# A change to a kernel

A Trainium2 kernel in Tile. Each change is traced through the code before it is run; then its result is given, and at the end why.

## The inputs

From the reference program:

~~~python
D_MODEL = 1024
BATCH = 1
SEQ = 512
DEPTH = 2
GRID_W = 64
CTX_LEN = 256
HEAD_DIM = 128
ROPE_THETA = 10000.0
EPS = 1e-6
NEG_INF = -1e30
RET_HEADS = 4
RET_DK = HEAD_DIM
RET_DV = HEAD_DIM
RET_WIDTH = RET_HEADS * RET_DV
RET_CHUNK = 128
ATT_Q_HEADS = 4
ATT_KV_HEADS = 2
ATT_GROUP = ATT_Q_HEADS // ATT_KV_HEADS
ATT_WIDTH = ATT_Q_HEADS * HEAD_DIM
ATT_KV_WIDTH = ATT_KV_HEADS * HEAD_DIM
WINDOW = 128
ATT_BLOCK = 128
EVEN_SPLITS = (RET_WIDTH, 2 * RET_WIDTH, 3 * RET_WIDTH, 4 * RET_WIDTH, 4 * RET_WIDTH + ATT_WIDTH, 4 * RET_WIDTH + ATT_WIDTH + ATT_KV_WIDTH)
EVEN_IN = 4 * RET_WIDTH + ATT_WIDTH + 2 * ATT_KV_WIDTH
EVEN_OUT = RET_WIDTH + ATT_WIDTH
HG_DK = 128
HG_HEADS = D_MODEL // HG_DK
HG_DV = D_MODEL // HG_HEADS
HG_FWIDTH = HG_HEADS * HG_DK
HG_VWIDTH = HG_HEADS * HG_DV
HG_CHUNK = 16
ODD_SPLITS = (HG_FWIDTH, 2 * HG_FWIDTH, 3 * HG_FWIDTH, 3 * HG_FWIDTH + HG_VWIDTH)
ODD_IN = 3 * HG_FWIDTH + 2 * HG_VWIDTH
MOE_GROUPS = 4
MOE_TOP_K = 2
~~~

The reference program's inputs, by name, type and shape:

~~~text
x: float32 [1, 512, 1024]
c: float32 [1, 1024]
ctx: float32 [1, 256, 1024]
c_ctx: float32 [1024]
ada_w: float32 [2, 1024, 6144]
ada_b: float32 [2, 6144]
norm_w: float32 [2, 2, 1024]
final_norm_w: float32 [1024]
ev_w_in: float32 [1, 1024, 3072]
ev_w_out: float32 [1, 1024, 1024]
ret_decay_raw: float32 [1, 2, 4]
att_sink: float32 [1, 4]
od_w_in: float32 [1, 1024, 5120]
od_w_out: float32 [1, 1024, 1024]
hg_lb_logits: float32 [2, 1024]
hg_norm_w: float32 [1, 128]
moe_wg: float32 [2, 1024, 4]
moe_bg: float32 [2, 4]
moe_we: float32 [2, 4, 1024, 8]
moe_be: float32 [2, 4, 8]
moe_w1: float32 [2, 32, 1024, 512]
moe_w3: float32 [2, 32, 1024, 512]
moe_w2: float32 [2, 32, 512, 1024]
~~~

## The kernel

This version passes the check below. Parts that the changes do not touch are left out, as marked.

~~~python
import math
from contextlib import ExitStack
import numpy as np
import concourse.bass as bass
import concourse.tile as tile
from concourse import mybir
F32 = mybir.dt.float32
F16 = mybir.dt.float16
BF = mybir.dt.bfloat16
I32 = mybir.dt.int32
AF = mybir.ActivationFunctionType
ALU = mybir.AluOpType
AX = mybir.AxisListType
PSUM = bass.MemoryType.PSUM
DRAM = bass.MemoryType.DRAM
D = 1024
NCTX = 256
NX = 512
NT = 768
SCALE = 128 ** -0.5
EPS = 1e-6
NE = 32
CAP = 96
NOV = 16
NCOL = NE + NOV
BIG = 1.0e6
WS = 2.0 ** 10
HS = 2.0 ** 5
YS = (2.0 ** 4, 2.0 ** 2)
UN = 1.0 / (WS * HS)
QS = 2.0 ** 4
PS = 2.0 ** 10
CONST_COLS = {}
def const_arrays():
    out = {}
    def put(group, name, a):
        a = np.asarray(a, np.float32)
        parts = out.setdefault(group, [])
        CONST_COLS[name] = (group, sum(p.shape[1] for p in parts), a.shape[1])
        parts.append(a)
    p = np.arange(128)
    rows = lambda a: np.tile(np.asarray(a)[None, :], (128, 1))
# ... lines 43 to 51 left out
    col = np.tile(np.arange(64, dtype=np.float32), 8)
# ... lines 53 to 68 left out
CONSTS = const_arrays()
class Kern:
    def __init__(s, ctx, tc, A):
        s.tc, s.nc, s.A, s.ctx = tc, tc.nc, A, ctx
        s.dbg = {k[4:]: v for k, v in A.items() if k.startswith("dbg_")}
        s.tog = 0
    def dump(s, name, view_out, tile_ap):
        if name in s.dbg:
            s.nc.gpsimd.dma_start(view_out(s.dbg[name]), tile_ap)
    def copy(s, out, in_, scale=None):
        s.tog ^= 1
        if s.tog:
            s.nc.scalar.activation(out, in_, AF.Copy, scale=1.0 if scale is None else scale)
        elif scale is None:
            s.nc.vector.tensor_copy(out, in_)
        else:
            s.nc.vector.tensor_scalar(out, in_, scale, None, op0=ALU.mult)
    def pool(s, name, bufs=1, side=None, psum=False):
        kw = dict(space=PSUM) if psum else {}
        return s.tc.tile_pool(name=name, bufs=bufs, side=side, reuse_waits="tile", **kw)
    def wtile(s, name):
        s.wn += 1
        r = s.rings[s.wn % len(s.rings)]
        return r.tile([128, 2048], F32, tag="w", name=name)
# ... lines 93 to 105 left out
    def wsplit(s, views, shape, pool, name="ws", raw=None, v=None, late=False):
# ... lines 107 to 109 left out
        hi = pool.tile([128, 2048], F16, tag=name + "h", name=name + "h").rearrange("p (a b) -> p a b", a=a)
        lo = pool.tile([128, 2048], F16, tag=name + "l", name=name + "l").rearrange("p (a b) -> p a b", a=a)
# ... lines 112 to 118 left out
    def mm(s, ps, lhsT, rhs, first, last):
        return s.nc.tensor.matmul(ps, lhsT, rhs, start=first, stop=last)
    def pace(s, ins, after, wait=True):
        cl = mybir.DependencyClass.Sync if wait else mybir.DependencyClass.NoSync
        s.tc.add_manual_dep(ins.ins, after.ins.name, mybir.DependencyInfo(cl, mybir.DependencyReason.DATA), reason="pace")
    def mm3(s, ps, L, R, f, first, last):
        fl, fr = f
        s.mm(ps, fl(L[0]), fr(R[0]), first, False)
        s.mm(ps, fl(L[0]), fr(R[1]), False, False)
        return s.mm(ps, fl(L[1]), fr(R[0]), False, last)
    def build(s):
        nc, tc, A, ctx = s.nc, s.tc, s.A, s.ctx
        s.const = ctx.enter_context(s.pool("const"))
        s.rings = [ctx.enter_context(s.pool("ring", bufs=4, side="right"))]
        s.wn = 0
        s.dram = ctx.enter_context(tc.tile_pool(name="dram", bufs=1, space=DRAM))
        s.small = ctx.enter_context(s.pool("small", bufs=3))
        s.xres = s.dram.tile([NT, D], F32, name="xres")
        s.xmid = [s.dram.tile([NT, D], F32, name=f"xmid{i}") for i in range(2)]
        s.h2d = [s.dram.tile([NT, D], F32, name=f"h2d{i}") for i in range(2)]
        s.yd = [s.dram.tile([2 * NT, D], F32, name=f"yd{i}") for i in range(2)]
        s.modd = [[s.dram.tile([8, 512], F32, name=f"modd{l}_{g}") for g in range(3)] for l in range(2)]
# ... lines 141 to 147 left out
    def cload(s, group, pool, q):
        n = CONSTS[group].shape[1]
        t = pool.tile([128, n], F32, name="c" + group)
        q.dma_start(t, s.A[group])
        for k, (g, o, w) in CONST_COLS.items():
            if g == group:
                s.C[k] = t[:, o:o + w]
    def consts(s, ps):
# ... lines 156 to 158 left out
        s.mhalf = s.const.tile([128, 8], F32, name="mhalf")
        nc.gpsimd.memset(s.mhalf, -0.5)
        rows = s.adap.tile([128, 128], F32, name="vrows")
# ... lines 162 to 170 left out
        s.vfm = s.const.tile([128, 128], F32, name="vfm")
        t = ps.tile([128, 512], F32, tag="g", name="vps")
        nc.tensor.transpose(t[:, :128], rows, s.ident)
        nc.vector.tensor_copy(s.vfm, t[:, :128])
        s.cT = s.adap.tile([128, 8, 2, 16], F32, name="cT")
        sc = s.adap.tile([128, 16], F32, name="silc")
# ... lines 177 to 180 left out
    def ada(s, l, g, ps):
        nc, A = s.nc, s.A
        def rows(dst, src, n):
            for j in range(n):
                nc.gpsimd.dma_start(dst[32 * j:32 * j + 32], src[:, j * 512:(j + 1) * 512].to_broadcast([32, 512]))
        ab = s.adap.tile([128, 512], F32, name="adab")
        rows(ab, A["ada_b"][l:l + 1, 2048 * g:2048 * g + 2048], 4)
        if g == 2:
            nb = s.adap.tile([128, 512], F32, name="adan")
            rows(nb, A["norm_w"][l, 1:2], 2)
        pt = ps.tile([128, 512], F32, tag="a", name="adaps")
# ... lines 192 to 197 left out
        m = s.adap.tile([128, 512], F32, name="modr")
        nc.vector.tensor_tensor(m, pt, ab, op=ALU.add)
        if g == 0:
            t = ps.tile([128, 512], F32, tag="a", name="modt")
            for cb in range(4):
                nc.tensor.transpose(t[:, cb * 128:(cb + 1) * 128], m[:, cb * 128:(cb + 1) * 128], s.ident)
            fm = s.const.tile([128, 2, 2, 8], F32, name=f"modfm{l}")
            tv = t.rearrange("p (cb part j r) -> p part j cb r", cb=4, part=2, j=2)
            nw = s.small.tile([128, 8], F32, name="nwh", bufs=1)
# ... lines 207 to 214 left out
        else:
# ... lines 216 to 218 left out
            t = ps.tile([128, 512], F32, tag="a", name="modt")
# ... lines 220 to 222 left out
            s.modr[l][g] = s.const.tile([128, 2 - l, 8], F32, name=f"modr{l}{g}")
# ... lines 224 to 226 left out
    def ada_half(s, hf, ps):
        nc, A = s.nc, s.A
        ab = s.adap.tile([128, 512], F32, tag=("adab", "adan")[hf], name="adah")
# ... lines 230 to 233 left out
        pt = ps.tile([128, 512], F32, tag="a", name="adaps")
# ... lines 235 to 244 left out
        m = s.adap.tile([128, 512], F32, tag="modr", name="modh")
        nc.vector.tensor_tensor(m, pt, ab, op=ALU.add)
        t = ps.tile([128, 512], F32, tag="a", name="modt")
        for cb in range(4):
            s.ada_end = nc.tensor.transpose(t[:, cb * 128:(cb + 1) * 128], m[:, cb * 128:(cb + 1) * 128], s.ident)
        if hf == 0:
            s.modfm[0] = s.const.tile([128, 2, 2, 8], F32, name="modfm0")
            s.nwh = s.small.tile([128, 8], F32, name="nwh", bufs=1)
# ... lines 253 to 255 left out
        u = s.small.tile([128, 2, 4, 2], F32, name="adau", bufs=2)
# ... lines 257 to 263 left out
    def ada_steps(s, ps, groups):
        for l, g in groups:
            yield from s.ada(l, g, ps)
    def mod_bc(s, l, part, st, pool, tag, q=None):
        t = pool.tile([128, D], F32, tag=tag, name=tag, bufs=1)
        g, pp = divmod(part, 2)
        src = s.modd[l][g].rearrange("(j st) n -> st j n", st=2)[st:st + 1, 2 * pp:2 * pp + 2]
        (q or s.nc.gpsimd).dma_start(t.rearrange("p (j n) -> p j n", j=2), src.to_broadcast([128, 2, 512]))
        return t
    def rstd(s, xt, junk, eng=None):
        nc = s.nc
        ss = s.small.tile([128, 1], F32, name="ss", bufs=4)
        nc.scalar.activation(junk, xt, AF.Square, accum_out=ss)
        v = s.small.tile([128, 1], F32, name="vv", bufs=4)
        (eng or nc.vector).tensor_scalar(v, ss, 1.0 / D, EPS, op0=ALU.mult, op1=ALU.add)
        r = s.small.tile([128, 1], F32, name="rr", bufs=4)
        nc.gpsimd.tensor_tensor(r, v, s.mhalf[:, 0:1], op=ALU.pow)
        return r
    def transpose8(s, dst, src, ps, tag):
        for hf in range(2):
            t = ps.tile([128, 512], F32, tag=tag, name="tp")
            for c in range(4):
                k = hf * 4 + c
                s.nc.tensor.transpose(t[:, c * 128:(c + 1) * 128], src[:, k * 128:(k + 1) * 128], s.ident)
            s.copy(dst(hf), t.rearrange("p (c n) -> p c n", c=4))
    def modulate(s, l, xn, hT, ks):
        nc = s.nc
        fm = s.modfm[l]
        for st, c0, c1 in ((0, NCTX, NT), (1, 0, NCTX)):
            for k in ks:
                sc, sh = fm[:, 1, st, k:k + 1], fm[:, 0, st, k:k + 1]
                nc.scalar.activation(hT[0][:, k, c0:c1], xn[:, k, c0:c1], AF.Identity, scale=sc, bias=sh)
                nc.vector.tensor_scalar(xn[:, k, c0:c1], xn[:, k, c0:c1], sc, sh, op0=ALU.mult, op1=ALU.add)
                nc.vector.tensor_tensor(hT[1][:, k, c0:c1], xn[:, k, c0:c1], hT[0][:, k, c0:c1], op=ALU.subtract)
    def halves(s, pool, shape, name, bufs=1):
        return [pool.tile(shape, F16, tag=name + x, name=name + x, bufs=bufs) for x in "hl"]
    def split_to(s, dst, src, scale):
        s.nc.scalar.activation(dst[0], src, AF.Copy, scale=scale)
        s.nc.vector.scalar_tensor_tensor(dst[1], src, scale, dst[0], op0=ALU.mult, op1=ALU.subtract)
    def proj_fm(s, ps, w, c0, hT, t0, t1):
        p = ps.tile([128, 512], F32, tag="g", name="px")[:, :t1 - t0]
        for k in range(8):
            s.mm3(p, w, hT, (lambda a: a[:, k, c0:c0 + 128], lambda a: a[:, k, t0:t1]), k == 0, k == 7)
        return p
    def proj_tm(s, ps, hT, t, ws, n):
        p = ps.tile([128, 512], F32, tag="g", name="pv")[:, :n]
        m = 8 // len(ws)
        for k in range(8):
            s.mm3(p, hT, ws[k // m], (lambda a: a[:, k, t * 128:(t + 1) * 128], lambda a: a[:, k % m]), k == 0, k == 7)
        return p
    def even(s):
        nc, tc, A = s.nc, s.tc, s.A
        with ExitStack() as es:
            pa = es.enter_context(s.pool("ev"))
            mid, es2 = ExitStack(), ExitStack()
            psp = es.enter_context(s.pool("evps", psum=True))
            class PS:
                def tile(_, shape, dt, tag, name):
                    return psp.tile(shape, dt, tag=tag, name=name, bufs={"g": 2, "s": 3, "t": 1, "o": 1, "a": 1}[tag])
# ... lines 323 to 326 left out
            proj = ExitStack()
            pwo = es2.enter_context(s.pool("evwo", side="right"))
            hT = s.halves(proj.enter_context(s.pool("evH", side="right")), [128, 8, NT], "hT")
            pw = mid.enter_context(s.pool("evwt", bufs=2))
            stage = ExitStack()
            st_ = stage.enter_context(s.pool("evstage", bufs=2))
            xnT = st_.tile([128, 8, NT], F32, name="xnT", bufs=1)
# ... lines 334 to 338 left out
            def x_tile(i, t):
                xt = st_.tile([128, D], F32, name="xt", bufs=5)
                nc.sync.dma_start(xt, s.src_rows(0, t))
                r = s.rstd(xt, junk[:, i * D:(i + 1) * D])
                nc.vector.tensor_scalar(xt, xt, r, None, op0=ALU.mult)
                s.transpose8(lambda hf: xnT[:, hf * 4:hf * 4 + 4, t * 128:(t + 1) * 128], xt, ps, "s")
# ... lines 345 to 360 left out
            sink = s.const.tile([128, 2, 4], F32, name="sink")
            nc.sync.dma_start(sink[:, 0], A["att_sink"].to_broadcast([128, 4]))
            lg = s.const.tile([128, 8], F32, name="lg")
# ... lines 364 to 367 left out
            def rope(dst, px):
                rot = wk.tile([128, 512], F32, name="rot")
                for q in range(4):
                    o = q ^ 1
                    nc.scalar.activation(rot[32 * q:32 * q + 32], px[32 * o:32 * o + 32], AF.Copy)
                nc.vector.tensor_tensor(rot, rot, s.C["ropes"], op=ALU.mult)
                t1 = wk.tile([128, 512], F32, name="t1")
                nc.vector.tensor_tensor(t1, px, s.C["ropec"], op=ALU.mult)
                nc.vector.tensor_tensor(t1, t1, rot, op=ALU.add)
                s.split_to(dst, t1, 1.0)
            def roped(w, c0, dst):
                rope([x[:, NCTX:] for x in dst], s.proj_fm(ps, w, c0, hT, NCTX, NT))
                s.split_to([x[:, :NCTX] for x in dst], s.proj_fm(ps, w, c0, hT, 0, NCTX), UN * QS)
# ... lines 381 to 398 left out
            lgx = s.const.tile([128, 3, 4], F32, name="lgx")
# ... lines 400 to 402 left out
            dl = ph.tile([128, 896], F32, name="dl")
# ... lines 404 to 410 left out
            for h in range(4):
# ... lines 412 to 422 left out
                gt = wk.tile([128, 1280], F32, tag="gt", name="gt")
# ... lines 424 to 428 left out
                if h == 3:
                    proj.close()
                    pool = es2.enter_context(s.pool("evwo2", side="right"))
                    wo[0][0] = s.wsplit(None, [4, 512], pool, "wo00", v=s.wo_load(wov, 0, 0))
                    raws = [s.wo_load(wov, a, 1) for a in range(2)]
                    def last():
                        wo[1] = [s.wsplit(None, [4, 512], pool, f"wo{a}1", v=raws[a], late=True) for a in range(2)]
# ... lines 436 to 440 left out
    def attend(s, g, b, aq, ak, av, y, sink, wk, ps):
# ... lines 442 to 444 left out
        mx = s.small.tile([128, 2, 2], F32, name="amx")
        sb = wk.tile([128, 2, 640], F32, tag="A", name="asb")
        pc = ps.tile([128, 512], F32, tag="s", name="spc")
        for hh in range(2):
            qb = lambda a: a[:, hh, b * 128:(b + 1) * 128]
            s.mm3(pc[:, hh * 256:hh * 256 + 256], aq, ak, (qb, lambda a: a[:, g, :NCTX]), True, True)
            if nl:
                sp = ps.tile([128, 512], F32, tag="s", name="sp")
# ... lines 453 to 460 left out
        ng = s.small.tile([128, 2], F32, name="ang")
        sc = SCALE / QS ** 2
        nc.vector.scalar_tensor_tensor(ng, mx[:, :, 1], -sc, sink[:, 1, 2 * g:2 * g + 2], op0=ALU.mult, op1=ALU.min)
        es = s.small.tile([128, 2], F32, name="aes")
        nc.vector.tensor_tensor(es, ng, sink[:, 0, 2 * g:2 * g + 2], op=ALU.add)
        nc.scalar.activation(es, es, AF.Exp)
        sm = s.small.tile([128, 2, 2], F32, name="asm")
        n = nl * 128 + 256
# ... lines 469 to 474 left out
        den = s.small.tile([128, 2], F32, name="aden")
        nc.vector.tensor_tensor(den, sm[:, :, 1], es, op=ALU.add)
        if nl:
            nc.vector.tensor_tensor(den, den, sm[:, :, 0], op=ALU.add)
# ... lines 479 to 482 left out
        pt = wk.tile([128, 2, 5, 256], F16, tag="gt", name="apt")
        pt = [pt[:, 0], pt[:, 1]]
        for i0 in range(0, len(kbs), 2):
            m_ = min(2, len(kbs) - i0)
            tp = ps.tile([128, 512], F32, tag="t", name="atp")
# ... lines 488 to 492 left out
        o = ps.tile([128, 512], F32, tag="o", name="ao")
# ... lines 494 to 497 left out
    def retain(s, h, qk, v, gt, y, lg, lgx, dl, wk, ps, step, last):
        nc = s.nc
        strips = wk.tile([128, 1536], F32, tag="A", name="strips")
# ... lines 501 to 507 left out
        e1 = wk.tile([128, 2, 128], F32, name="e1", bufs=1)
# ... lines 509 to 516 left out
        for ctx_, q0, n, tiles, tag in ((0, NCTX, NX, (0, 1, 2, 3, 4, 5), "o"), (1, 0, NCTX, (0, 1), "t")):
            o = ps.tile([128, 512], F32, tag=tag, name="ro")[:, :n]
            for i, J in enumerate(tiles):
                sp = ps.tile([128, 512], F32, tag="s", name="rs")[:, :n]
# ... lines 521 to 526 left out
                a = wk.tile([128, 512], F32, name="t1")[:, :n]
                nc.vector.scalar_tensor_tensor(a, sp, SCALE / QS, d, op0=ALU.mult, op1=ALU.mult)
                a2 = [x[:, :n] for x in s.halves(wk, [128, 512], "ra", bufs=3)]
                s.split_to(a2, a, 1.0)
                s.mm3(o, v, a2, (lambda x: x[:, J, h * 128:(h + 1) * 128], lambda x: x), i == 0, i == len(tiles) - 1)
                if i % 2:
                    step()
            sq = wk.tile([128, 512], F32, name="t1")[:, :n]
            nc.scalar.activation(sq, o, AF.Square, scale=QS ** -2)
            ms = ps.tile([128, 512], F32, tag="s", name="rms")[:, :n]
# ... lines 537 to 543 left out
        for q0, n, o, sq in parts:
            nc.scalar.activation(sq, sq, AF.Exp, scale=-0.5)
            t = wk.tile([128, 512], F32, name="rot")[:, :n]
# ... lines 547 to 549 left out
    def src_rows(s, l, t):
        A = s.A
        if l == 0:
            return A["ctx"][0, t * 128:(t + 1) * 128] if t < 2 else A["x"][0, (t - 2) * 128:(t - 1) * 128]
        return s.xres[t * 128:(t + 1) * 128]
    def wo_load(s, w_out, a, b):
        wv = w_out.rearrange("(k p) n -> p k n", p=128)
        return s.wload(wv[:, a * 4:a * 4 + 4, b * 512:(b + 1) * 512], [4, 512])
    def route_prep(s, l, streams, ps, tag):
# ... lines 559 to 565 left out
        for st in streams:
            V.tensor_tensor(q, wge, s.modr[l][1][:, st][:, :, None].to_broadcast([128, 8, 36]), op=ALU.mult)
            V.tensor_reduce(red, q.rearrange("p k n -> p n k"), axis=AX.X, op=ALU.add)
            lb = ps.tile([128, 512], F32, tag=tag, name="lb")[:, :36]
            s.mm(lb, s.C["ones"], red, True, True)
            s.bgm[st] = s.const.tile([128, 36], F32, tag="bgm", name="bgm", bufs=2)
            V.scalar_tensor_tensor(s.bgm[st], lb, 128.0, bge, op0=ALU.mult, op1=ALU.add)
    def mix_out(s, l, y, yc0, wo, tiles, ks, ps, tags):
        nc, tc, A = s.nc, s.tc, s.A
        T = len(tiles)
        un = 1.0 / (WS * YS[l])
        with ExitStack() as es:
            R = s.route_state(l, T)
            with ExitStack() as es2:
# ... lines 580 to 582 left out
                wge = bp.tile([128, 8, 36], F32, name="wge")
# ... lines 584 to 586 left out
                for j, (n, b) in enumerate(order):
                    t = tiles[n]
                    i, c0, st = t - (6 - T), t * 128 - yc0, int(t < 2)
                    if b == 0:
                        if n == 0 or st != int(tiles[n - 1] < 2):
                            m2, m4, m3 = [s.mod_bc(l, part, st, bp, f"m{part}") for part in (2, 4, 3)]
                        xrs[n] = wk.tile([128, D], F32, name="oxr")
# ... lines 594 to 597 left out
                    p = ps.tile([128, 512], F32, tag=tags["po"][j % 3], name="po")
# ... lines 599 to 608 left out
                    xT = wk.tile([128, 8, 128], F32, name="oxT", bufs=1)
                    for hf in range(2):
                        tp = ps.tile([128, 512], F32, tag=tags["tp"], name="tp")
# ... lines 612 to 615 left out
                    lp = ps.tile([128, 512], F32, tag=tags["lp"], name="lp")
                    for k in range(8):
                        s.mm(lp[:, :36], xT[:, k], wge[:, k], k == 0, k == 7)
                    r = s.rstd(xr, wk.tile([128, D], BF, tag="r12", name="ojk", bufs=1))
                    h2 = wk.tile([128, D], F32, name="oh2", bufs=1)
                    nc.vector.scalar_tensor_tensor(h2, xr, r, m4, op0=ALU.mult, op1=ALU.mult)
                    hp = wk.tile([128, D], F32, name="ohp", bufs=1)
# ... lines 623 to 627 left out
    def route_state(s, l, T):
        nc = s.nc
        c = lambda shape, nm, dt=F32: s.const.tile(shape, dt, tag=nm, name=f"{nm}{l}")
        R = dict(l=l, T=T, oh=c([128, T, 2, 32], "roh"), pos=c([128, T, 2], "rpos"), gate=c([128, T, 2], "rgate"),
                 cb=c([128, 2 * T + 1, 32], "rcb", BF), tab=[])
        nc.gpsimd.memset(R["cb"][:, T], 0.0)
        if l == 0:
            s.tri = s.const.tile([128, 2, 128], BF, name="tri")
            nc.gpsimd.tensor_tensor(s.tri[:, 0], s.C["ltri"], s.ident, op=ALU.subtract)
            nc.gpsimd.memset(s.tri[:, 1], 1.0)
        s.R = R
        return R
    def route_tile(s, R, m, i, lp, r, bgm, wk, ps):
        nc, V, C = s.nc, s.nc.vector, s.C
        T = R["T"]
        oh, pos, gate, cb = R["oh"][:, i], R["pos"][:, i], R["gate"][:, i], R["cb"]
        n = [0]
        def tl(shape, dt=F32, bufs=2):
            n[0] += 1
            return wk.tile(shape, dt, name=f"r{n[0]}", bufs=bufs)
        L = tl([128, 36])
        V.scalar_tensor_tensor(L, lp[:, :36], r, bgm, op0=ALU.mult, op1=ALU.add)
        G, E = L[:, 0:4], L[:, 4:36]
# ... lines 651 to 670 left out
        pp = ps.tile([128, 512], F32, tag=R["tags"]["lp"], name="pp")[:, :32]
# ... lines 672 to 683 left out
        eg = tl([128, 4])
        nc.scalar.activation(eg, G, AF.Exp, bias=gs[:, 0:1], accum_out=gs[:, 1:2])
        V.tensor_tensor(gs[:, 2:3], m8[:, 1:2], m8[:, 0:1], op=ALU.subtract)
        nc.scalar.activation(gs[:, 2:3], gs[:, 2:3], AF.Exp)
        V.tensor_scalar(gs[:, 3:4], gs[:, 2:3], 1.0, gs[:, 1:2], op0=ALU.add, op1=ALU.mult)
        V.reciprocal(gate[:, 0:1], gs[:, 3:4])
        V.tensor_tensor(gate[:, 1:2], gs[:, 2:3], gate[:, 0:1], op=ALU.mult)
        for k in range(2):
            V.tensor_scalar(rhs[:, k, 2], oh[:, k], gate[:, k:k + 1], None, op0=ALU.mult)
        if m == 0:
            R["ps"] = [ps.tile([128, 512], F32, tag=t, name="tab" + t)[:, :96] for t in R["tags"]["tab"]]
        sl = tl([128, 2, 2, 128], bufs=1)
        for g, nm in enumerate(("p64", "p32")):
            for k in range(2):
                V.tensor_scalar(sl[:, g, k], C[nm], pos[:, k:k + 1], None, op0=ALU.is_equal)
                s.mm(R["ps"][g], sl[:, g, k], rhs[:, k].rearrange("p a b -> p (a b)"), m == 0 and k == 0, m == T - 1 and k == 1)
    def table(s, R, tp, g, n, wk, name):
        nc, V = s.nc, s.nc.vector
        tv = tp.rearrange("p (a b) -> p a b", a=3)
        mul, half = ((2.0, "half"), (4.0, "quart"))[g]
        z = wk.tile([128, 2, n], F32, tag="r8" if name == "m" else "tz" + name, name="tz" + name, bufs=2 if name == "m" else 1)
        V.tensor_scalar(z, tv[:, 0:2], 0.0, BIG, op0=ALU.is_equal, op1=ALU.mult)
        u = wk.tile([128, 2, n], F32, tag="r8" if name == "m" else "tu" + name, name="tu" + name, bufs=2 if name == "m" else 1)
        V.tensor_scalar(u, tv[:, 0:2], mul, s.C[half], op0=ALU.mult, op1=ALU.add)
        ix = s.const.tile([128, 2, n], I32, name=f"ix{name}{g}{R['l']}")
        V.tensor_tensor(ix, u, z, op=ALU.add)
        gt = s.const.tile([128, n], F32, name=f"gt{name}{g}{R['l']}")
        nc.scalar.activation(gt, tv[:, 2], AF.Copy)
        return ix, gt
    def tables(s, R, ps, wk):
        R["tab"] = [s.table(R, R["ps"][g], g, 32, wk, "m") for g in range(2)]
        T = R["T"]
        pp = ps.tile([128, 512], F32, tag=R["tags"]["lp"], name="cnt")[:, :32]
        s.mm(pp, s.tri[:, 1], R["cb"][:, 2 * T], True, True)
        R["tot"] = s.const.tile([128, 32], F32, tag="tot", name=f"tot{R['l']}")
        s.nc.vector.tensor_copy(R["tot"], pp)
        R["fl"] = s.const.tile([128, 32], I32, tag="fl", name=f"fl{R['l']}")
        s.nc.vector.tensor_scalar(R["fl"], R["tot"], 64.0, None, op0=ALU.is_gt)
    def overflow(s, R, mp, bank):
        nc, V, C = s.nc, s.nc.vector, s.C
        T, l = R["T"], R["l"]
        J = 2 * T
        n = [0]
        def tl(shape, dt=F32):
            n[0] += 1
            return mp.tile(shape, dt, name=f"o{n[0]}")
        def tt(o, a, b, op):
            V.tensor_tensor(o, a, b, op=op)
        tot = R["tot"]
        pkf = R["pos"].rearrange("p t k -> p (t k)")
        ohf = R["oh"].rearrange("p t k e -> p (t k) e")
        ge = tl([128, J, 8])
        tt(ge, pkf[:, :, None].to_broadcast([128, J, 8]), C["capm"][:, None, :].to_broadcast([128, J, 8]), ALU.is_ge)
        jj = tl([128, J])
        V.tensor_reduce(jj, ge, axis=AX.X, op=ALU.add)
        slot = tl([128, J])
        V.scalar_tensor_tensor(slot, jj, -float(CAP), pkf, op0=ALU.mult, op1=ALU.add)
        oe = tl([128, 32, 8])
        tt(oe, tot[:, :, None].to_broadcast([128, 32, 8]), C["capm"][:, None, :].to_broadcast([128, 32, 8]), ALU.is_gt)
        ov = tl([128, 3, 32])
        V.tensor_reduce(ov[:, 0], oe, axis=AX.X, op=ALU.add)
        V.tensor_tensor_scan(ov[:, 1], C["all1"][:, :32], ov[:, 0], 0.0, ALU.mult, ALU.add)
        tt(ov[:, 2], ov[:, 1], ov[:, 0], ALU.subtract)
        ob = C["iota48"][:, None, 0:NOV].to_broadcast([128, 32, NOV])
        om = tl([128, 2, 32, NOV])
        tt(om[:, 0], ob, ov[:, 2, :, None].to_broadcast([128, 32, NOV]), ALU.is_ge)
        tt(om[:, 1], ob, ov[:, 1, :, None].to_broadcast([128, 32, NOV]), ALU.is_lt)
        tt(om[:, 0], om[:, 0], om[:, 1], ALU.mult)
        tt(om[:, 0], om[:, 0], C["iota48"][:, 0:32, None].to_broadcast([128, 32, NOV]), ALU.mult)
        oef = tl([128, NOV])
        V.tensor_reduce(oef, om[:, 0].rearrange("p e b -> p b e"), axis=AX.X, op=ALU.add)
        oi = s.const.tile([128, NOV + 1], I32, name=f"oi{l}")
        V.tensor_copy(oi[:, 0:NOV], oef)
        V.tensor_copy(oi[:, NOV:NOV + 1], ov[:, 1, 31:32])
        tmp = tl([128, J, 32])
        tt(tmp, ohf, ov[:, None, 2].to_broadcast([128, J, 32]), ALU.mult)
        oc = tl([128, J])
        V.tensor_reduce(oc, tmp, axis=AX.X, op=ALU.add)
        tt(oc, oc, jj, ALU.add)
        j0 = tl([128, J])
        V.tensor_scalar(j0, jj, 0.0, None, op0=ALU.is_gt)
        tt(oc, oc, j0, ALU.mult)
        o16 = tl([128, J, NOV])
        tt(o16, C["iota48"][:, None, 1:NOV + 1].to_broadcast([128, J, NOV]), oc[:, :, None].to_broadcast([128, J, NOV]),
           ALU.is_equal)
        rhs = tl([128, J, 3, NOV])
        tv = C["tok6" if T == 6 else "tok4"][:, :4 * T].rearrange("p (j a) -> p j a", a=2)
        for i in range(2):
            tt(rhs[:, :, i], o16, tv[:, :, i:i + 1].to_broadcast([128, J, NOV]), ALU.mult)
        gf = R["gate"].rearrange("p t k -> p (t k)")
        tt(rhs[:, :, 2], o16, gf[:, :, None].to_broadcast([128, J, NOV]), ALU.mult)
        R["otab"] = []
        for g, nm in enumerate(("p64", "p32")):
            sl = mp.tile([128, J, 128], F32, name="osl")
            tt(sl, C[nm][:, None, :].to_broadcast([128, J, 128]), slot[:, :, None].to_broadcast([128, J, 128]), ALU.is_equal)
            tp = bank[:, 128 + 128 * g:128 + 128 * g + 3 * NOV]
            for j in range(J):
                s.mm(tp, sl[:, j], rhs[:, j].rearrange("p a b -> p (a b)"), j == 0, j == J - 1)
            R["otab"].append(s.table(R, tp, g, NOV, mp, f"o{g}"))
        R["oi"] = oi
    def moe(s, l):
        nc, tc, A = s.nc, s.tc, s.A
        ntok = (6, 4)[l] * 128
        w1 = A["moe_w1"][l].rearrange("e (p k) n -> e p k n", p=128)
        w3 = A["moe_w3"][l].rearrange("e (p k) n -> e p k n", p=128)
        w2 = A["moe_w2"][l].rearrange("e (k p) n -> e p k n", p=128)
        hv = [s.h2d[l][:ntok].rearrange("t (h n) -> (t h) n", h=m) for m in (2, 4)]
        yv = [s.yd[l][:2 * ntok].rearrange("t (h n) -> (t h) n", h=m) for m in (2, 4)]
        with ExitStack() as es:
            rb = es.enter_context(s.pool(f"ringb{l}", bufs=(2, 3)[l], side="right"))
            ra = es.enter_context(s.pool(f"ringa{l}", bufs=4, side="right"))
            rc = es.enter_context(s.pool(f"ringc{l}", side="right")) if l == 0 else rb
            mp = es.enter_context(s.pool(f"moe{l}"))
            wk = es.enter_context(s.pool(f"moew{l}", bufs=2))
            pst = es.enter_context(s.pool(f"moet{l}", bufs=2, psum=True))
            psa = es.enter_context(s.pool(f"moea{l}", bufs=3, psum=True))
            pso = es.enter_context(s.pool(f"moeo{l}", psum=True))
            psy = es.enter_context(s.pool(f"moey{l}", bufs=2, psum=True))
            NG = 4
            hg = []
            for i in range(NG):
                a = mp.tile([128, 512], F32, name=f"hga{i}")
                b = mp.tile([128, 256], F32, name=f"hgb{i}")
                nc.gpsimd.memset(a, 0.0)
                nc.gpsimd.memset(b, 0.0)
                hg.append((a, b))
            scat, turn, chain, gathers = [], [0], [], []
            ahead = [-1, -1, -2, -2] + [[0, 0, 1, 1, 2, 2, 3, 3, 5, 5], [0, 0, 0, 1, 1, 1, 2, 2, 3, 3]][l]
            def columns(e):
                return [(ix[:, 0, e:e + 1], ix[:, 1, e:e + 1], gt[:, e:e + 1]) for ix, gt in s.R["tab"]]
            def gather(e, cols):
                for g, m in ((0, 2), (1, 4)):
                    i = nc.gpsimd.indirect_dma_start(
                        out=hg[e % NG][g], out_offset=None, in_=hv[g],
                        in_offset=bass.IndirectOffsetOnAxis(ap=cols[g][0], axis=0),
                        bounds_check=ntok * m - 1, oob_is_err=False)
                    if e in (0, 1):
                        tc.keep_in_program_order(i)
                    gathers.append(i)
            def scatter(yt, cols, g):
                m = (2, 4)[g]
                i = nc.gpsimd.indirect_dma_start(
                    out=yv[g], out_offset=bass.IndirectOffsetOnAxis(ap=cols[g][1], axis=0),
                    in_=yt, in_offset=None, bounds_check=2 * ntok * m - 1, oob_is_err=False)
                for j in (scat if len(scat) < 2 * NE else scat[:2 * NE - 2] + scat[2 * NE:]):
                    tc.declare_no_dep(i.ins, j.ins, reason="other rows")
                scat.append(i)
            def at(wv, e, k0, k1):
                if isinstance(e, int):
                    return wv[e, :, k0:k1]
                return wv[bass.ds(e, 1), :, k0:k1].rearrange("a p k n -> (a p) k n")
            def wdma(e, dst, src):
                x = nc.sync.dma_start(dst, src)
                if isinstance(e, int):
                    if chain:
                        s.pace(x, chain[-1], False)
                    if len(chain) < len(ahead):
                        if ahead[len(chain)] >= 0:
                            s.pace(x, s.marks[ahead[len(chain)]])
                        elif ahead[len(chain)] == -2:
                            s.pace(x, s.oxr1, True)
                    elif len(chain) < len(ahead) + 2:
                        s.pace(x, gathers[3])
                    chain.append(x)
            def load13(e):
                r = []
                for a in range(2):
                    t = (ra, ra, ra, ra, rb, rb, rc)[turn[0] % 7].tile([128, 2, 4, 512], F32, name="mw")
                    turn[0] += 1
                    for i, wv in enumerate((w1, w3)):
                        wdma(e, t[:, i], at(wv, e, 4 * a, 4 * a + 4))
                    r.append(t)
                return r
            def load2(e):
                r = [s.wtile("mw").rearrange("p (a b) -> p a b", a=2) for _ in range(2)]
                for a in range(2):
                    wdma(e, r[a], at(w2, e, 2 * a, 2 * a + 2))
                return r
            def xpose(e, g):
                n = (4, 2)[g]
                x = wk.tile([128, n, 128], F32, name="xa" if g == 0 else "xb")
                t = pst.tile([128, 512], F32, tag="t", name="xt")
                for c in range(n):
                    i = nc.tensor.transpose(t[:, c * 128:(c + 1) * 128], hg[e % NG][g][:, c * 128:(c + 1) * 128], s.ident)
                    if e < 2:
                        tc.keep_in_program_order(i)
                v = t[:, :n * 128].rearrange("p (c n) -> p c n", c=n)
                if g == 0:
                    nc.scalar.activation(x, v, AF.Copy)
                else:
                    nc.vector.tensor_copy(x, v)
                return x
            zero = mp.tile([128, 256], BF, name="zero")
            nc.gpsimd.memset(zero, 0.0)
            def when(e, work, out):
                if e not in flag:
                    flag[e] = nc.values_load(s.R["fl"][0:1, e:e + 1], engines=[mybir.EngineType.PE], min_val=0, max_val=1)
                with tc.If(flag[e] > 0) as c:
                    work()
                with c.Else():
                    s.mm(out[:, :256], zero[:, :128], zero, True, True)
            def up_a(w, x):
                pa = psa.tile([128, 512], F32, tag="a", name="pa")
                for k in range(8):
                    wt = w[k // 4][:, :, k % 4]
                    for h in range(2):
                        s.mm(pa[64 * h:64 * h + 64], x[:, k % 4, 64 * (k // 4):64 * (k // 4) + 64],
                             wt[:, :, h * 256:h * 256 + 256], k == 0, k == 7)
                return pa
            def up_b(pb, w, x):
                for k in range(8):
                    wt = w[k // 4][:, :, k % 4]
                    for q in range(4):
                        s.mm(pb[32 * q:32 * q + 32, :256], x[:, k % 2, 32 * (k // 2):32 * (k // 2) + 32],
                             wt[:, :, q * 128:q * 128 + 128], k == 0, k == 7)
            def gate(g, p, c0, n):
                nc.scalar.activation(g[:, c0:c0 + n], p[:, :n], AF.Silu)
                nc.vector.tensor_tensor(g[:, c0:c0 + n], g[:, c0:c0 + n], p[:, n:2 * n], op=ALU.mult)
            def gxpose(g):
                t = pst.tile([128, 512], F32, tag="t", name="gt")
                for c in range(3):
                    nc.tensor.transpose(t[:, c * 128:(c + 1) * 128], g[:, c * 128:(c + 1) * 128], s.ident)
                gT = wk.tile([128, 384], F32, name="gT")
                nc.vector.tensor_copy(gT, t[:, :384])
                return gT
            def down_a(w, gT, cols):
                ya = psy.tile([128, 512], F32, tag="y", name="ya")
                for f in range(4):
                    wt = w[f // 2][:, f % 2]
                    lh = gT[:, (f % 2) * 128 + 64 * (f // 2):(f % 2) * 128 + 64 * (f // 2) + 64]
                    for h in range(2):
                        s.mm(ya[64 * h:64 * h + 64], lh, wt[:, h * 512:h * 512 + 512], f == 0, f == 3)
                sa = wk.tile([128, 512], F32, name="sa")
                if l == 0:
                    nc.scalar.activation(sa, ya, AF.Copy, scale=cols[0][2])
                else:
                    nc.vector.scalar_tensor_tensor(sa, ya, cols[0][2], m5a, op0=ALU.mult, op1=ALU.mult)
                scatter(sa, cols, 0)
            def down_b(yb, w, gT):
                for f in range(4):
                    wt = w[f // 2][:, f % 2]
                    for q in range(4):
                        s.mm(yb[32 * q:32 * q + 32, :256], gT[:, 256 + 32 * f:288 + 32 * f], wt[:, q * 256:q * 256 + 256], f == 0, f == 3)
            def tail_b(yb, cols):
                sb = wk.tile([128, 256], F32, name="sb")
                if l == 0:
                    nc.vector.tensor_scalar(sb, yb[:, :256], cols[1][2], None, op0=ALU.mult)
                else:
                    nc.vector.scalar_tensor_tensor(sb, yb[:, :256], cols[1][2], m5b, op0=ALU.mult, op1=ALU.mult)
                scatter(sb, cols, 1)
            pbt = lambda: psa.tile([128, 512], F32, tag="a", name="pb")
            ybt = lambda: psy.tile([128, 512], F32, tag="y", name="yb")
            flag = {}
            gather(0, columns(0))
            gather(1, columns(1))
            if l == 1:
                m5a, m5b = mp.tile([128, 512], F32, name="m5a"), mp.tile([128, 256], F32, name="m5b")
                for t, m in ((m5a, 2), (m5b, 4)):
                    n = D // m
                    for i in range(m):
                        src = s.modd[1][2][4 + 2 * (i * n // 512):5 + 2 * (i * n // 512), i * n % 512:i * n % 512 + n]
                        s.pace(nc.gpsimd.dma_start(t[128 // m * i:128 // m * (i + 1)], src.to_broadcast([128 // m, n])), gathers[3], False)
            w2t = [load2(0), load2(1)]
            w13 = [load13(0), load13(1), load13(2)]
            xs = {0: [xpose(0, 0), xpose(0, 1)]}
            g, pb, yb, gT = {}, {}, {}, {}
            for e in range(NE + 1):
                if e < NE:
                    if e + 2 < NE:
                        gather(e + 2, columns(e + 2))
                    if 0 < e < NE - 2:
                        w13.append(load13(e + 2))
                    if e > 1:
                        w2t.append(load2(e))
                if e:
                    gate(g[e - 1], pb[e - 1], 256, 128)
                if e < NE:
                    pa = up_a(w13[e], xs[e][0])
                if e:
                    gT[e - 1] = gxpose(g[e - 1])
                if e + 1 < NE:
                    xs[e + 1] = [xpose(e + 1, 0), xpose(e + 1, 1)]
                if e < NE:
                    g[e] = wk.tile([128, 384], F32, name="gg")
                    gate(g[e], pa, 0, 256)
                if e > 1:
                    tail_b(yb[e - 2], columns(e - 2))
                if e:
                    down_a(w2t[e - 1], gT[e - 1], columns(e - 1))
                if e < NE:
                    pb[e] = pbt()
                    when(e, lambda: up_b(pb[e], w13[e], xs[e][1]), pb[e])
                if e:
                    yb[e - 1] = ybt()
                    when(e - 1, lambda: down_b(yb[e - 1], w2t[e - 1], gT[e - 1]), yb[e - 1])
                if e == 8:
                    s.overflow(s.R, mp, pso.tile([128, 512], F32, name="ov"))
                if e == 16:
                    nov = nc.values_load(s.R["oi"][0:1, NOV:NOV + 1], min_val=0, max_val=NOV)
            tail_b(yb[NE - 1], columns(NE - 1))
            if l == 1:
                big = lambda pool: pool.tile([128, 2, 4, 512], F32, name="mw").rearrange("p a b c -> p (a b c)")
                fin = s.final_load(big(ra), big(ra))
            else:
                s.vraw = s.vload(0)
            with tc.For_i(0, nov, 1) as o:
                cols = []
                for ix, gt in s.R["otab"]:
                    c = wk.tile([128, 2], I32, name="ocol")
                    nc.vector.tensor_copy(c[:, 0:1], ix[:, 0, bass.ds(o, 1)])
                    nc.vector.tensor_copy(c[:, 1:2], ix[:, 1, bass.ds(o, 1)])
                    g = wk.tile([128, 1], F32, name="ogate")
                    nc.vector.tensor_copy(g, gt[:, bass.ds(o, 1)])
                    cols.append((c[:, 0:1], c[:, 1:2], g))
                e = nc.values_load(s.R["oi"][0:1, bass.ds(o, 1)], engines=[mybir.EngineType.SP], min_val=0, max_val=NE - 1)
                gather(NE, cols)
                w, wd = load13(e), load2(e)
                pa = up_a(w, xpose(NE, 0))
                xb, p = xpose(NE, 1), pbt()
                up_b(p, w, xb)
                gg = wk.tile([128, 384], F32, name="gg")
                gate(gg, pa, 0, 256)
                gate(gg, p, 256, 128)
                t = gxpose(gg)
                down_a(wd, t, cols)
                p = ybt()
                down_b(p, wd, t)
                tail_b(p, cols)
            if l == 1:
                s.final(fin, big(ra), big(ra), big(rb))
    def combine_load(s, l, t, wk, ntok):
        nc = s.nc
        r = [wk.tile([128, D], F32, name=n, bufs=b) for n, b in (("cxm", 3), ("cy0", 3), ("cy1", 3))]
        x = t if l == 0 else t + 2
        nc.sync.dma_start(r[1], s.yd[l][t * 128:(t + 1) * 128])
        nc.sync.dma_start(r[2], s.yd[l][ntok + t * 128:ntok + (t + 1) * 128])
        nc.sync.dma_start(r[0], s.xmid[l][x * 128:(x + 1) * 128])
        return r
    def combine(s, tiles, m5=None, eng=None, pin=False):
        nc = s.nc
        xm, y0, y1 = tiles
        i = (eng or nc.gpsimd).tensor_tensor(y0, y0, y1, op=ALU.add)
        if pin:
            s.tc.keep_in_program_order(i)
        if m5 is not None:
            i = nc.vector.tensor_tensor(y0, y0, m5, op=ALU.mult)
            if pin:
                s.tc.keep_in_program_order(i)
        nc.vector.tensor_tensor(y0, y0, xm, op=ALU.add)
        return y0
    def vload(s, b):
        win = s.A["od_w_in"][0].rearrange("(k p) n -> p k n", p=128)
        return [s.wload(win[:, 4 * a:4 * a + 4, 3072 + 512 * b:3584 + 512 * b], [4, 512]) for a in range(2)]
    def odd(s):
        nc, tc, A = s.nc, s.tc, s.A
        V = nc.vector
        with ExitStack() as es:
            pa = es.enter_context(s.pool("od"))
            mid, es2, proj = ExitStack(), ExitStack(), ExitStack()
            psp = es.enter_context(s.pool("odps", psum=True))
            class PS:
                def tile(_, shape, dt, tag, name):
                    return psp.tile(shape, dt, tag=tag, name=name, bufs={"g": 3, "s": 2, "t": 2, "o": 1}[tag])
            ps = PS()
            y = s.halves(pa, [128, 8, NX], "oyT")
            pw = es2.enter_context(s.pool("odwt", bufs=4, side="right"))
            hT = s.halves(proj.enter_context(s.pool("odH", side="right")), [128, 8, NT], "hT")
            win = A["od_w_in"][0].rearrange("(k p) n -> p k n", p=128)
            ph = mid.enter_context(s.pool("odh"))
            v = ph.tile([128, 6, D], F32, name="ov")
            fm = s.modfm[1]
            with s.pool("odstage", bufs=2) as st_:
                vweights = lambda raws: [s.wsplit(None, [4, 512], pw, v=v_) for v_ in raws]
                with tc.manual_schedule(engines={mybir.EngineType.SP}):
                    wv = vweights(s.vraw)
                    m5 = [s.mod_bc(0, 5, 1, st_, "m5_1", nc.sync)]
                    cl = [s.combine_load(0, 0, st_, NT)]
                    cl.append(s.combine_load(0, 1, st_, NT))
                    wv1 = vweights(s.vload(1))
                    m5 = [s.mod_bc(0, 5, 0, st_, "m5_0", nc.sync)] + m5
                    cl.append(s.combine_load(0, 2, st_, NT))
                for t in range(6):
                    sti = 0 if t >= 2 else 1
                    if t < 3:
                        cl.append(s.combine_load(0, t + 3, st_, NT))
                    xt = s.combine(cl[t], m5[sti], nc.gpsimd if t else V, t == 1)
                    if t >= 2:
                        nc.gpsimd.dma_start(s.xres[t * 128:(t + 1) * 128], xt)
                    xn = st_.tile([128, D], F32, name="xn")
                    r = s.rstd(xt, xn)
                    nc.scalar.activation(xn, xt, AF.Copy, scale=r)
                    for hf in range(2):
                        tp = ps.tile([128, 512], F32, tag="t", name="tp")
                        for c in range(4):
                            k = hf * 4 + c
                            nc.tensor.transpose(tp[:, c * 128:(c + 1) * 128], xn[:, k * 128:(k + 1) * 128], s.ident)
                        h32 = st_.tile([128, 4, 128], F32, name="h32")
                        bc = lambda part: fm[:, part, sti, 4 * hf:4 * hf + 4, None].to_broadcast([128, 4, 128])
                        hs = [x[:, 4 * hf:4 * hf + 4, t * 128:(t + 1) * 128] for x in hT]
                        V.tensor_tensor(h32, tp.rearrange("p (c n) -> p c n", c=4), bc(1), op=ALU.mult)
                        V.tensor_tensor(h32, h32, bc(0), op=ALU.add)
                        nc.scalar.activation(hs[0], h32, AF.Copy)
                        V.tensor_tensor(hs[1], h32, hs[0], op=ALU.subtract)
                    for b, w in enumerate((wv, wv1)):
                        nc.scalar.activation(v[:, t, b * 512:b * 512 + 512], s.proj_tm(ps, hT, t, w, 512), AF.Copy, scale=UN)
            wk = mid.enter_context(s.pool("odw"))
            lb = ph.tile([128, 7, 8], F32, name="lb")
            l0, l1 = s.vfm[:, 56:64], s.vfm[:, 64:72]
            V.tensor_tensor(lb[:, 0], l0, l1, op=ALU.max)
            V.tensor_tensor(lb[:, 1], l0, lb[:, 0], op=ALU.subtract)
            V.tensor_tensor(lb[:, 2], l1, lb[:, 0], op=ALU.subtract)
            nc.scalar.activation(lb[:, 1:3], lb[:, 1:3], AF.Exp)
            V.tensor_tensor(lb[:, 1], lb[:, 1], lb[:, 2], op=ALU.add)
# ... lines 1097 to 1101 left out
            rst = ph.tile([128, 6, 128], F32, name="rst")
# ... lines 1103 to 1105 left out
            for h in range(8):
                def wpair(c0, c1):
                    return s.wsplit([win[:, :, c + h * 128:c + h * 128 + 128] for c in (c0, c1)], [8, 256], pw)
# ... lines 1109 to 1115 left out
                sg = wk.tile([128, 2, NT], F32, name="sig", bufs=2)
# ... lines 1117 to 1119 left out
                gs = wk.tile([128, NX], F32, name="gs", bufs=2)
# ... lines 1121 to 1123 left out
                q = wk.tile([128, NX], F32, name="q", bufs=2)
                V.tensor_scalar(q, s.proj_fm(ps, wq, 0, hT, NCTX, NT), UN, None, op0=ALU.mult)
                if h == 7:
                    proj.close()
                    pool = es2.enter_context(s.pool("odwo", side="right"))
                    raws = [s.wo_load(wov, a, 1) for a in range(2)]
                    def last():
                        wo[1] = [s.wsplit(None, [4, 512], pool, f"wo{a}1", v=raws[a], late=True) for a in range(2)]
# ... lines 1132 to 1135 left out
    def hgrn(s, h, q, sg, gs, v, y, lb, wk, ps, last):
        nc = s.nc
        V = nc.vector
        R2 = range(2)
        lf = wk.tile([128, 2, NT], F32, tag="lk", name="lf")
# ... lines 1141 to 1143 left out
        a = wk.tile([128, 2, NT], F32, name="a")
# ... lines 1145 to 1147 left out
        kp = wk.tile([128, 2, NT], F32, tag="lk", name="kp")
        ge = wk.tile([128, 2, 6], F32, name="ge", bufs=2)
# ... lines 1150 to 1159 left out
        qp = wk.tile([128, 2, NX], F32, name="qp")
        nc.scalar.activation(qp, al, AF.Exp)
        V.tensor_tensor(qp, qp, q2, op=ALU.mult)
        eq = wk.tile([128, 2, 1024], F32, name="eq")
        ek = wk.tile([128, 2, 1024], F32, name="ek")
        def sides(d, n):
            hn = n // 2
            return (slice(hn, n), slice(0, hn), hn - 1) if d == 0 else (slice(0, hn), slice(hn, n), hn)
# ... lines 1168 to 1192 left out
        sps = [ps.tile([128, 512], F32, tag="s", name="hs") for d in R2]
# ... lines 1194 to 1209 left out
        for d in R2:
            sp = sps[d]
            am = wk.tile([128, 4, 128], F32, tag="am", name="am", bufs=2)
# ... lines 1213 to 1215 left out
            kt = wk.tile([128, 5, 128], F32, name="kt", bufs=1)
            for i0, m in ((0, 4), (4, 1)):
                tp = ps.tile([128, 512], F32, tag="t", name="ktp")
# ... lines 1219 to 1222 left out
            S = wk.tile([128, 5, 128], F32, name="S", bufs=2)
            for i in range(5):
                t = order[i]
                u = ps.tile([128, 512], F32, tag="t", name="u")[:, :128]
# ... lines 1227 to 1235 left out
        o = ps.tile([128, 512], F32, tag="o", name="ho")
# ... lines 1237 to 1241 left out
        sq = wk.tile([128, 512], F32, tag="am", name="hsq", bufs=2)
        nc.scalar.activation(sq, o, AF.Square)
        ms = ps.tile([128, 512], F32, tag="s", name="hms")
# ... lines 1245 to 1250 left out
        s.split_to([x[:, h] for x in y], gs, 0.5 * UN * YS[1])
    def final_load(s, a, b):
        q = s.nc.sync
        xm = a.rearrange("p (t d) -> p t d", t=4)
        for t in range(4):
            q.dma_start(xm[:, t], s.xmid[1][(t + 2) * 128:(t + 3) * 128])
        fw = b[:, D:2 * D]
        q.dma_start(fw, s.A["final_norm_w"].rearrange("(a d) -> a d", a=1).to_broadcast([128, D]))
        return xm, fw
    def final(s, fin, a, b, c):
        nc = s.nc
        xm, fw = fin
        y0, y1, o = [x.rearrange("p (t d) -> p t d", t=4) for x in (a, b, c)]
        yv = s.yd[1][:2 * NX].rearrange("(k t p) d -> k p t d", k=2, p=128)
# ... lines 1265 to 1276 left out
def body(tc, A):
    with ExitStack() as ctx:
        Kern(ctx, tc, A).build()
_INS = ['x', 'c', 'ctx', 'c_ctx', 'ada_w', 'ada_b', 'norm_w', 'final_norm_w', 'ev_w_in', 'ev_w_out', 'ret_decay_raw',
        'att_sink', 'od_w_in', 'od_w_out', 'hg_lb_logits', 'hg_norm_w',
        'moe_w1', 'moe_w3', 'moe_w2']
def layouts(inputs):
    we = np.asarray(inputs["moe_we"]).transpose(0, 2, 1, 3).reshape(2, D, 32)
    wge = np.concatenate([np.asarray(inputs["moe_wg"]), we], 2).reshape(2, 8, 128, 36).transpose(0, 2, 1, 3)
    bge = np.concatenate([np.asarray(inputs["moe_bg"]), np.asarray(inputs["moe_be"]).reshape(2, 32)], 1)
    return {**CONSTS, "wge": np.ascontiguousarray(wge), "bge": np.ascontiguousarray(bge)}
def kernel(**inputs):
# ... lines 1289 to 1295 left out
    for k, a in arrays.items():
        A[k[3:]] = nc.dram_tensor(k, a.shape, mybir.dt.from_np(a.dtype), kind="ExternalInput").ap()
    A["out"] = nc.dram_tensor("out0", (1, NX, D), F32, kind="ExternalOutput").ap()
# ... lines 1299 to 1303 left out
~~~

## The check

Each version is built for the chip and then run in the instruction-level simulator with its race detector on. The run must end, and the outputs must be finite and agree with the reference within bounds. A version can fail by a data race, a semaphore race, a deadlock, NaN or inf, wrong values, a read of memory that it has not written, or a refusal by the build. The simulator fills memory that was never written with NaN and refuses most reads of bytes that still belong to an earlier tile. Tile gives a tile its slot at its first write; tiles of one tag take their slots in the order in which the code first writes them, while other ready work may be reordered; a deadlock over slots is found when the kernel is built.

## Change 1, to the kernel above

~~~diff
--- before.py
+++ after.py
@@ -791,8 +791,9 @@
         yv = [s.yd[l][:2 * ntok].rearrange("t (h n) -> (t h) n", h=m) for m in (2, 4)]
         with ExitStack() as es:
             rb = es.enter_context(s.pool(f"ringb{l}", bufs=(2, 3)[l], side="right"))
-            ra = es.enter_context(s.pool(f"ringa{l}", bufs=4, side="right"))
-            rc = es.enter_context(s.pool(f"ringc{l}", side="right")) if l == 0 else rb
+            ra = es.enter_context(s.pool(f"ringa{l}", bufs=(4, 3)[l], side="right"))
+            rc = es.enter_context(s.pool(f"ringc{l}", side="right"))
+            ring = [ra] * (4, 3)[l] + [rb] * (2, 3)[l] + [rc]
             mp = es.enter_context(s.pool(f"moe{l}"))
             wk = es.enter_context(s.pool(f"moew{l}", bufs=2))
             pst = es.enter_context(s.pool(f"moet{l}", bufs=2, psum=True))
@@ -808,7 +809,7 @@
                 nc.gpsimd.memset(b, 0.0)
                 hg.append((a, b))
             scat, turn, chain, gathers = [], [0], [], []
-            ahead = [-1, -1, -2, -2] + [[0, 0, 1, 1, 2, 2, 3, 3, 5, 5], [0, 0, 0, 1, 1, 1, 2, 2, 3, 3]][l]
+            ahead = [-1, -1, -2, -2] + [[0, 0, 1, 1, 2, 2, 3, 3, 5, 5, 5, 5], [0, 0, 0, 1, 1, 1, 3, 3, 3, 3, 3, 3]][l]
             def columns(e):
                 return [(ix[:, 0, e:e + 1], ix[:, 1, e:e + 1], gt[:, e:e + 1]) for ix, gt in s.R["tab"]]
             def gather(e, cols):
@@ -848,7 +849,7 @@
             def load13(e):
                 r = []
                 for a in range(2):
-                    t = (ra, ra, ra, ra, rb, rb, rc)[turn[0] % 7].tile([128, 2, 4, 512], F32, name="mw")
+                    t = ring[turn[0] % 7].tile([128, 2, 4, 512], F32, name="mw")
                     turn[0] += 1
                     for i, wv in enumerate((w1, w3)):
                         wdma(e, t[:, i], at(wv, e, 4 * a, 4 * a + 4))
@@ -983,7 +984,7 @@
             tail_b(yb[NE - 1], columns(NE - 1))
             if l == 1:
                 big = lambda pool: pool.tile([128, 2, 4, 512], F32, name="mw").rearrange("p a b c -> p (a b c)")
-                fin = s.final_load(big(ra), big(ra))
+                fin = s.final_load(big(rb), big(rb))
             else:
                 s.vraw = s.vload(0)
             with tc.For_i(0, nov, 1) as o:
~~~

### Trace

1. Hunks in order.
- Pools: `ra` goes from 4 slots to `(4, 3)[l]`. `rc` becomes its own one-slot pool in both layers, where layer 1 had aliased `rb`. A list `ring` is added.
- `ahead`: each layer's tail grows from 10 to 12 entries, and layer 1's `2,2` becomes `3,3`.
- `load13`: the tile comes from `ring[turn[0] % 7]`.
- Layer 1 `final_load`: both big tiles come from `rb`, not `ra`.

2. Does the ring still have seven entries? At l=0 it is 4 + 2 + 1 = 7, with ra at 0-3, rb at 4-5 and rc at 6, exactly the old tuple. At l=1 it is 3 + 3 + 1 = 7, with ra at 0-2, rb at 3-5 and rc at 6. Entry counts equal slot counts (`bufs=(4, 3)[l]`, `bufs=(2, 3)[l]`, default 1), so no pool is asked for more live tiles than it owns in one turn of the ring.

3. Does SBUF grow? A tile `[128, 2, 4, 512]` F32 is 4096 × 4 = 16 KiB per partition. Layer 1 held 4 + 3 = 7 tiles and now holds 3 + 3 + 1 = 7, so 112 KiB both times. Layer 0 is unchanged. Only addresses move inside that stretch. Tiles meet different earlier tenants, but the pools carry `reuse_waits="tile"` and every earlier tenant precedes them in the code.

4. Could the weight rotation deadlock at l=1? Before the loop, experts 0-2 take turns 0-5: ra ×3, rb ×3. At e=1 `load13(3)` takes turn 6 (rc, fresh) and turn 7 (ra), which needs turn 0's tile, expert 0's. Its readers are `up_a` and `up_b` of trip e=0, already written. Middle trip e=15 loads expert 17 at turns 34 and 35: index 6 (rc, previous tenant turn 27, expert 13) and index 0 (ra, turn 28, expert 14). Expert 14 finished its up matmuls at e=14. Last load, e=29: expert 31 takes turns 62 and 63, indices 6 and 0, replacing turns 55 and 56, experts 27 and 28. Every wait points backwards.

5. Do the two final tiles fit in `rb`? The last rb turns are 59 (index 3, expert 29), 60 and 61 (indices 4 and 5, expert 30). `fin = s.final_load(big(rb), big(rb))` takes slots as those experts finish, and both loads are written after trip 32. They stay live until `final`.

6. Does the overflow loop want an rb slot while two are held? `turn[0]` is 64 there, and 64 % 7 = 1, so its `load13(e)` uses indices 1 and 2: ra and ra. With three ra slots and expert 31's turn-63 tile already finished, two are available. `load2` uses the separate `s.rings` pool. At l=0 indices 1 and 2 are also ra, as before.

7. After the loop, `s.final(fin, big(ra), big(ra), big(rb))` needs two ra of three (loop tiles done) and one rb: 2 + 1 = 3 of 3. It fits exactly. All three tiles are the same `[128, 2, 4, 512]`, so the views `t=4` of 1024 columns stay valid. Most of `final`'s body is left out; its printed views do not depend on the source pool.

8. Does anything read unwritten bytes in the fin tiles? `xm` is filled by four DMAs of 1024 columns; `fw` fills columns 1024-2047 of the other tile, and `return xm, fw` exposes only those. Nothing printed reads the remainder.

9. Do the pacing indices stay valid? `ahead` now has 16 entries. `load2(0)` and `load2(1)` make 4 DMAs, `load13(0..2)` make 12, so all 16 come before the loop. Entries 14 and 15 used to wait on `gathers[3]`; they now wait on `marks[5]` (l=0) or `marks[3]` (l=1), indices that the old lists already used. Building of `marks` is left out.

10. What was lost with that wait? Entries 14 and 15 write turn 5's tile. The gathers touch `hg` and `h2d`, sharing no bytes with it, so the old edge was not guarding data. The `len(ahead) + 2` branch now catches entries 16 and 17, the first two DMAs of `load13(3)` at e=1. `gathers` holds at least four entries by then (`gather(0)`, `gather(1)`), and those precede the loads, so no cycle arises.

11. Does ring order on SP matter? `s.pace(x, chain[-1], False)` follows the code order, and the marks are nondecreasing, 0,0,0,1,1,1,3…, so no later DMA is held behind a mark after it.

12. Weighing: no fault was found. The riskiest access is the third rb tile for `final` with two held across the loop; it is closed by `bufs=(2, 3)[l]` together with 64 % 7 = 1 sending the loop to ra. Remaining doubt lies in the unseen `final` and mark code. The forecast is a pass.

Verdict before the run: it passes the check (chance of passing: 88 in 100).

### Result

The version passed the check. It also gave the right result on a Trainium2 chip.

## Why change 1 passed

A near version deadlocked:

~~~text
DeadlockException: Deadlock detected!
Tile mw_17884 (needed by I-17846, BassTileLoopBlock from kernel.py::990) is waiting for a slot of tag 'mw' (without tag= or offset=, a tile's tag is its name) of pool 'ringa1' (bufs=3); only 2 of that tag's slots are held (by mw_17839, mw_17840), but this control-flow block can't start until as many are free as its body uses.
If the tiles on a line above must be live at the same time, raise bufs= for their tag or give some of them another tag.
  line 1300, in kernel: with tile.TileContext(nc) as tc:
~~~

From that version to this one:

~~~diff
--- before.py
+++ after.py
@@ -985,5 +985,5 @@
             if l == 1:
                 big = lambda pool: pool.tile([128, 2, 4, 512], F32, name="mw").rearrange("p a b c -> p (a b c)")
-                fin = s.final_load(big(ra), big(ra))
+                fin = s.final_load(big(rb), big(rb))
             else:
                 s.vraw = s.vload(0)
~~~

It could most easily have broken at the overflow loop of layer 1, where slots of `ringa1` must be free before the block can start. 32 experts take 64 turns before it. 64 % 7 = 1, so its `load13(e)` takes entries 1 and 2 of `ring`, both `ra`, which now has `(4, 3)[l]` = 3 slots.

The line that keeps it right is `fin = s.final_load(big(rb), big(rb))`. The two final tiles are filled before the loop and read after it by `s.final(fin, big(ra), big(ra), big(rb))`, so they are live across the loop. In `rb` they hold 2 of 3. The loop finds its two `ra` slots, and `final` takes two `ra` and the third `rb`.

The near version differs only in `big(ra), big(ra)`. Then 2 of 3 `ra` slots are held, most likely by the fin pair (mw_17839, mw_17840), one is free and the body needs two. The message says this block "can't start until as many are free as its body uses". That rule comes from the message; the counts come from the code.

The kernel before the change held the fin pair in `ra` too, but had 4 slots there: 2 + 2.

The trace in hindsight. Steps 5 to 7 decided it: the fin pair held in `rb`, the loop sent to `ra` by 64 % 7 = 1, and 2 + 1 = 3 of 3 `rb` for `final`. Recounted, turns 59, 60 and 61 are the last `rb` ones, and turns 64 and 65 are entries 1 and 2. Steps 7 and 9 rested partly on left-out lines, the body of `final` and the building of `marks`; step 12 named both as open. The pass, in the simulator and on the chip, settles those doubts for this input. Step 6 did not state that the whole loop block waits for its slots at once; the near version's message adds that.

To carry over. When a ring loses a slot or tiles move between rings, add the tiles held across a control-flow block to those of the same tag its body takes from the same pool, and compare the sum with that tag's `bufs`.
